# A change to a kernel

A Trainium2 kernel in raw Bass. Each change is traced through the code before it is run; then its result is given, and at the end why.

## The inputs

From the reference program:

~~~python
D_MODEL = 2048
BATCH = 1
SEQ = 256
DEPTH = 1
DEC_BATCH = 1
DEC_SEQ = 32
PAST_LEN = 256
CHUNK = 64
Q_BLOCK = 128
ROPE_THETA = 500000.0
EPS = 1e-6
A_HEADS = 8
A_KV_HEADS = 2
A_HEAD_DIM = 128
A_ROT = A_HEAD_DIM // 4
A_WIDTH = A_HEADS * A_HEAD_DIM
IDX_HEADS = 16
IDX_DIM = 64
IDX_ROT = IDX_DIM // 4
TOPK_MAX = 256
B_HEADS = 8
Q_LORA = 512
KV_LORA = 512
NOPE_DIM = 128
ROPE_DIM = 64
V_DIM = 128
B_WIDTH = B_HEADS * V_DIM
SPLIT_SIZES = (A_WIDTH, A_KV_HEADS * A_HEAD_DIM, A_KV_HEADS * A_HEAD_DIM, A_WIDTH,
               IDX_HEADS * IDX_DIM, IDX_DIM, IDX_HEADS,
               Q_LORA, KV_LORA, ROPE_DIM, B_WIDTH, 2 * D_MODEL)
PROJ_WIDTH = sum(SPLIT_SIZES)
kernel_name = 'dsa_mla_gated_hybrid_stream_step'
_drawn_inputs = setup_inputs
def setup_inputs(seed: int = 0) -> dict:
    key = jax.random.key(seed)
    ks = jax.random.split(key, 20)
    f32 = jnp.float32
    nrm = lambda k, shape, s: jax.random.normal(k, shape, f32) * s
    return {
        'x_prompt': nrm(ks[0], (BATCH, SEQ, D_MODEL), 1.0),
        'x_sample': nrm(ks[1], (DEC_BATCH, DEC_SEQ, D_MODEL), 1.0),
        'cache_a_k': nrm(ks[2], (DEPTH, DEC_BATCH, PAST_LEN, A_KV_HEADS, A_HEAD_DIM), 1.0),
        'cache_a_v': nrm(ks[3], (DEPTH, DEC_BATCH, PAST_LEN, A_KV_HEADS, A_HEAD_DIM), 1.0),
        'cache_idx_k': nrm(ks[4], (DEPTH, DEC_BATCH, PAST_LEN, IDX_DIM), 1.0),
        'cache_mla_ckv': nrm(ks[5], (DEPTH, DEC_BATCH, PAST_LEN, KV_LORA), 1.0),
        'cache_mla_krope': nrm(ks[6], (DEPTH, DEC_BATCH, PAST_LEN, ROPE_DIM), 1.0),
        'norm_g': 1.0 + nrm(ks[7], (DEPTH, D_MODEL), 0.01),
        'w_in': nrm(ks[8], (DEPTH, D_MODEL, PROJ_WIDTH), D_MODEL ** -0.5),
        'w_uq': nrm(ks[9], (DEPTH, Q_LORA, B_HEADS, NOPE_DIM + ROPE_DIM), Q_LORA ** -0.5),
        'q_norm_g': 1.0 + nrm(ks[10], (DEPTH, Q_LORA), 0.01),
        'kv_norm_g': 1.0 + nrm(ks[11], (DEPTH, KV_LORA), 0.01),
        'w_uk': nrm(ks[12], (DEPTH, KV_LORA, B_HEADS, NOPE_DIM), KV_LORA ** -0.5),
        'w_uv': nrm(ks[13], (DEPTH, KV_LORA, B_HEADS, V_DIM), KV_LORA ** -0.5),
        'w_o_a': nrm(ks[14], (DEPTH, A_WIDTH, D_MODEL), A_WIDTH ** -0.5),
        'w_o_b': nrm(ks[15], (DEPTH, B_WIDTH, D_MODEL), B_WIDTH ** -0.5),
        'w_out': nrm(ks[16], (DEPTH, D_MODEL, D_MODEL), D_MODEL ** -0.5),
        'final_g': 1.0 + nrm(ks[17], (D_MODEL,), 0.01),
    }
def setup_inputs(seed=0):
    import zlib
    import numpy as np
    out = dict(_drawn_inputs(seed))
    spreads = {}
    factors = {'cache_mla_krope': 3.687,
     'norm_g': 5.558,
     'q_norm_g': 8.0,
     'kv_norm_g': 5.511,
     'final_g': 5.651}
    for name, (base, spread) in spreads.items():
        noise = np.random.default_rng([zlib.crc32(name.encode()), seed]).standard_normal(out[name].shape)
        drawn = base * np.exp(spread * noise) if base else spread * noise
        out[name] = __import__('jax').numpy.asarray(drawn.astype(out[name].dtype))
    for name, factor in factors.items():
        out[name] = (out[name] * factor).astype(out[name].dtype)
    return out
~~~

## The kernel

This version passes the check below. Parts that the changes do not touch are left out, as marked.

~~~python
from contextlib import ExitStack
import numpy as np
import concourse.bass as bass
from concourse import mybir
F32 = mybir.dt.float32
F32R = mybir.dt.float32r
ALU = mybir.AluOpType
ACT = mybir.ActivationFunctionType
AX_X = mybir.AxisListType.X
P = 128
D_MODEL = 2048
SEQ, DEC, PAST = 256, 32, 256
NTOK = DEC + SEQ
NKEY = PAST + NTOK
CHUNK = 64
# ... lines 16 to 19 left out
IDX_HEADS, IDX_DIM = 16, 64
B_HEADS, NOPE, ROPE = 8, 128, 64
LORA = 512
KD = D_MODEL // P
KL = LORA // P
KH = KD // 2
TOPK_PROMPT = SEQ // 4
TOPK_SAMPLE = (PAST + DEC) // 4
NEG = -1e30
TAKEN = -3e38
A_SCALE = A_DIM ** -0.5
# ... lines 31 to 39 stand in the diff
OUT_BANKS = ((4, 5, 6), (0, 1, 7))
LAST_HALVES = ((slice(0, 256), 7), (slice(256, 512), 2))
RAW = 4
G_SMALL, G_IQ, G_AK, G_AV, G_CQ, G_AQ, G_FILL_A, G_FILL_B, G_MG, G_GATE, G_END = 0, 1, 5, 6, 7, 11, 15, 19, 23, 31, 39
STEP_AK = 2 * G_AK
# ... lines 45 to 64 left out
PIECE = KH // 2
# ... lines 66 to 70 left out
def small_cols(k, n):
    first = 1024 * (k % KH // QUARTER) + P * (k % QUARTER)
# ... lines 73 to 76 left out
class Tally:
    def __init__(self, sem):
        self.sem, self.n, self.it, self.per = sem, 0, None, 0
    def add(self, ins):
# ... lines 81 to 86 left out
        self.it, self.per, self.start = it, per, self.n
    def leave(self, turns):
        assert self.n - self.start == self.per, (self.n - self.start, self.per)
        self.n, self.it = self.start + self.per * turns, None
# ... lines 91 to 103 left out
UNITS = attention_units()
N_A = sum(u[0] == "A" for u in UNITS)
KEYS = [(0, PAST + DEC), (PROMPT, P), (PROMPT, 2 * P)]
KEY_TILES = [[(0, P, 0), (P, P, 1), (2 * P, DEC, 2)], [(0, P, 3)], [(0, P, 3), (P, P, 4)]]
# ... lines 108 to 121 left out
SWAP_16 = [(i + 16) % 32 for i in range(32)]
SWAP_8 = [(i + 8) % 16 if i < 16 else i for i in range(32)]
def hybrid_layer(nc, d):
# ... lines 125 to 134 left out
    with ctx:
        def sem(name):
            return ctx.enter_context(nc.semaphore(name))
        def at(name, shape, offset, dtype=F32):
# ... lines 139 to 149 left out
        (norm_g, x_hi, x_lo, small_t, raw, w_hi, w_lo, ident, ones, rope_tab, lora_g, small_u, x_rstd, o_base) = row(
            -(-nc.sbuf_base // 64) * 64,
            ("norm_g_sb", [P, KD]), ("x_hi", [P, KD, NTOK], F32R), ("x_lo", [P, KD, NTOK], F32R), ("small_t", [P, 16]),
            ("raw", [P, RAW, 2048]),
            ("w_hi", [P, 2, 2048], F32R), ("w_lo", [P, 2, 2048], F32R), ("ident_sb", [P, P]), ("ones", [P, P]),
            ("rope_sb", [P, 6, NTOK]), ("lora_g", [P, 2, KL]), ("small_u", [P, 12]),
# ... lines 156 to 158 left out
        o_t, arena = at("o_t", [P, 16, NTOK], o_base)
        z_stage, z_shuf, z_cos, sq_z, lat_var, lat_r, _ = row(
# ... lines 161 to 166 left out
        kr_t, _ = at("kr_t", [P, 2, NKEY], arena)
        x_t, _ = at("x_t", [P, KD, NTOK], at_y)
        x_sq, x_ss, x_var, x_root, w_iw, w_iwg, d_end = row(at_x, ("x_sq", [P, KD, NTOK]), ("x_ss", [P, NTOK]), ("x_var", [P, NTOK]),
# ... lines 170 to 172 left out
        probs_a, probs_ta, aq_t, ka_t, va_past, kv_tok, work, at_l = row(
# ... lines 174 to 182 left out
        iq_t, _ = at("iq_t", [P, 8, NTOK], at_f)
        lora_z, _ = at("lora_z", [P, 2, KL, NTOK], at_f)
        ik_t, ik_z, kr_swap, iw_q, _ = row(at_x, ("ik_t", [P, NKEY]), ("ik_z", [P, NTOK]), ("kr_swap", [P, NTOK]),
                                           ("iw_q", [P, NTOK]))
        ckv_hi, ckv_lo, _ = row(at_x, ("ckv_hi", [P, KL, NKEY], F32R), ("ckv_lo", [P, KL, NKEY], F32R))
        probs_b, probs_tb, p_end = row(at_x, ("probs_b", [P, AHEAD + 1, PAST + DEC]), ("probs_tb", [P, 2, 3, P]))
        assert p_end <= at_f - 32 * NTOK
        qn_t, kb_t, qr_z, at_v = row(
# ... lines 191 to 202 left out
        og_hi, gate_t, gate_x, y_a, y_b, _ = row(
# ... lines 204 to 210 left out
        m_s, _ = at("m_s", [P, KD, DEC], arena)
        ps = ctx.enter_context(nc.psum_tensor("ps", [P, 8, 512], F32))
# ... lines 213 to 218 stand in the diff
        raw_landed = [sem(f"raw_landed{i}") for i in range(RAW)]
        hi_done, lo_done, step_done = sem("hi_done"), sem("lo_done"), sem("step_done")
        pair_read, stage_used = sem("pair_read"), sem("stage_used")
        x_landed = [sem(f"x_landed{i}") for i in range(len(PARTS))]
        small_landed = [sem(f"small_landed{i}") for i in range(len(PARTS))]
        hi_begun, lo_begun = sem("hi_begun"), sem("lo_begun")
        halves_cleared = sem("halves_cleared")
        rope_landed, lora_g_landed = sem("rope_landed"), sem("lora_g_landed")
        consts_landed, past_landed, va_landed = sem("consts_landed"), sem("past_landed"), sem("va_landed")
        ckv_past_landed, res_landed, fg_landed = sem("ckv_past_landed"), sem("res_landed"), sem("fg_landed")
        xsq_done, xss_done, xsum_ready, xvar_done, xroot_done = (
            sem(n) for n in ("xsq_done", "xss_done", "xsum_ready", "xvar_done", "xroot_done"))
        xhi_done, xlo_done = sem("xhi_done"), sem("xlo_done")
        small_copied, roped, tr_ready, tr_copied = (sem(n) for n in ("small_copied", "roped", "tr_ready", "tr_copied"))
# ... lines 233 to 235 left out
        lat_hi, lat_lo, past_lat_hi, past_lat_lo, tok_ready, tok_copied = (
            sem(n) for n in ("lat_hi", "lat_lo", "past_lat_hi", "past_lat_lo", "tok_ready",
                             "tok_copied"))
# ... lines 239 to 243 left out
        pt_ready, pt_copied, o_ready, o_copied = (sem(n) for n in ("pt_ready", "pt_copied", "o_ready", "o_copied"))
        uq_ready, uq_copied, q_roped = sem("uq_ready"), sem("uq_copied"), sem("q_roped")
        qabs_ready, qabs_copied, qat_ready, qa_hi_done, qa_lo_done = (
            sem(n) for n in ("qabs_ready", "qabs_copied", "qat_ready", "qa_hi_done", "qa_lo_done"))
        ckv_old_landed, oabs_ready, oabs_copied, oabs_turned = (
            sem(n) for n in ("ckv_old_landed", "oabs_ready", "oabs_copied", "oabs_turned"))
        uk_ready, uk_copied, uv_ready, uv_copied = (sem(n) for n in ("uk_ready", "uk_copied", "uv_ready", "uv_copied"))
        gate_ready, gate_used, gated_hi_done, gated_lo_done = (
            sem(n) for n in ("gate_ready", "gate_used", "gated_hi_done", "gated_lo_done"))
        y_read, m_done, merge_done = sem("y_read"), sem("m_done"), sem("merge_done")
        raw_read, rows_ready, h_added, h_squared, h_ready = (
# ... lines 255 to 261 stand in the diff
        cos_done, selected, masks_copied = sem("cos_done"), sem("selected"), sem("masks_copied")
        dve_self = sem("dve_self")
        kv_out, ckv_out, y_out = sem("kv_out"), sem("ckv_out"), sem("y_out")
        block = ctx.enter_context(nc.Block())
        def landed(step, it=0):
            return 16 * (step // RAW + 1) - (16 if step % RAW < 2 else 0) + 16 * it
        @block.sync
        def _(sp):
            for i, (k0, n) in enumerate(PARTS):
                dst = raw[:, k0 // KH, small_cols(k0, n)].rearrange("p (k n) -> p k n", k=n)
                sp.dma_start(dst, d["w_small"][:, k0:k0 + n, :]).then_inc(small_landed[i], 16)
                sp.dma_start(x_t[:, k0:k0 + n, :], d["x_t"][:, k0:k0 + n, :]).then_inc(x_landed[i], 16)
            def load(step, src, it=0, part=slice(0, 2048)):
# ... lines 275 to 280 left out
                dst = raw[:, step % RAW, part].rearrange("p (k n) -> p k n", k=src.shape[1])
# ... lines 282 to 287 left out
            for j in range(8):
# ... lines 289 to 291 left out
                if j == 0:
                    for p, done in enumerate((first_landed, raw_landed[2])):
                        dst = raw[:, 2, 1024 * p:1024 * p + 1024].rearrange("p (k n) -> p k n", k=PIECE)
# ... lines 295 to 326 left out
            for tt, part, parts, by_act, count in ((1, 0, 2, True, 1), (1, 1, 2, False, 1), (0, 0, 2, True, 2),
                                                   (2, 0, 4, False, 2), (2, 1, 4, True, 3),
                                                   (2, 2, 4, False, 3), (2, 3, 4, True, 4), (0, 1, 2, False, 0)):
                (t0, n) = TOK[tt]
                if by_act:
                    sp.wait_ge(h_ready_act, count)
                elif count == 0:
                    sp.wait_ge(h_ready_pool, 1)
# ... lines 335 to 341 stand in the diff
        def _(pool):
            pool.memset(ones[:], 1.0).then_inc(ones_set, 1)
            pool.memset(w_iwg[:], 0.0).then_inc(iw_cleared, 1)
# ... lines 345 to 351 left out
            pool.dma_start(rope_tab[:], d["rope_tab"].rearrange("c p t -> p c t")).then_inc(rope_landed, 16)
            for b, name in enumerate(("q_norm_g", "kv_norm_g")):
                pool.dma_start(lora_g[:, b, :], d[name]).then_inc(lora_g_landed, 16)
            pool.dma_start(ident[:], d["ident"]).then_inc(ident_landed, 16)
            pool.dma_start(sel[:], d["sel"]).then_inc(ident_landed, 16)
            for half in range(2):
                pool.dma_start(kr_t[64 * half:64 * half + 64, half, 0:PAST], d["cache_mla_krope"]).then_inc(past_landed, 16)
            pool.wait_ge(xss_done, 1)
            pool.wait_ge(xlo_done, KD)
# ... lines 361 to 367 stand in the diff
                pool.dma_start(ik_t[64 * half:64 * half + 64, 0:PAST], d["cache_idx_k"]).then_inc(past_landed, 16)
            pool.dma_start(ka_t[:, :, 0:PAST], d["cache_a_k"]).then_inc(past_landed, 16)
# ... lines 370 to 385 stand in the diff
            pool.dma_start(d["new_a_k"], ka_t[:, :, NEW:NKEY]).then_inc(kv_out, 16)
            pool.wait_ge(tr_copied, 4)
# ... lines 388 to 390 left out
            def add_squares(b):
                pool.wait_ge(sq_done, b + 1)
                for n in (2, 1):
                    if n == 1:
                        pool.wait_ge(sq_added, 2 * b + 1)
                    pool.tensor_tensor(sq_z[:, 0:n, :], sq_z[:, 0:n, :], sq_z[:, n:2 * n, :], ALU.add).then_inc(sq_added, 1)
# ... lines 397 to 403 stand in the diff
            for group in range(G_AQ, G_FILL_A):
                cosine(group)
                if group == G_AQ + 2:
                    pool.wait_ge(selected, 1)
                    for q in range(1, 4):
                        pool.tensor_copy(work[DEC * q:DEC * q + DEC, 0, :], work[0:DEC, 0, :]).then_inc(masks_copied, 1)
                        pool.wait_ge(masks_copied, q)
            pool.wait_ge(selected, 3)
# ... lines 412 to 415 left out
            pool.dma_start(d["new_ckv"], lora_z[:, 1, :, :]).then_inc(ckv_out, 16)
# ... lines 417 to 423 stand in the diff
            pool.wait_ge(h_rstd, 1)
            pool.wait_ge(h_weighted, 1)
            pool.tensor_scalar(h_tok[0:DEC, 0, 1024:2048], h_tok[0:DEC, 0, 1024:2048], rstd[0:DEC, 0:1], None, ALU.mult)\
# ... lines 427 to 431 left out
        def _(pe):
            def three(out, hi, lo, x_h, x_l, first, last):
                nc.tensor.matmul(out, hi, x_h, start=first, stop=False)
                nc.tensor.matmul(out, hi, x_l, start=False, stop=False)
                return nc.tensor.matmul(out, lo, x_h, start=False, stop=last)
            def weights(step, k):
                cols = 1536 if STEP_UQ <= step < STEP_UKT else 2048
# ... lines 439 to 448 stand in the diff
                    pe.wait_ge(lo_done, 2 * (step + RAW * it) + p + 1)
                    ks = range(PIECE * p, PIECE * p + PIECE)
                    tile_part(step, group, half, 0, ks, x_h, x_l)
                    tile_part(step, group, half, 1, ks, x_h, x_l).then_inc(step_done, 1)
            def fill(first_group, part):
                for i in part:
                    group, piece, m, k = first_group + i // (4 * KH), i // KH % 4, i // PIECE % 2, i % PIECE
                    half, p = piece // 2, piece % 2
                    if i % (4 * KH) == 0:
                        pe.wait_ge(pair_read, group - 1)
# ... lines 459 to 477 left out
            def head_weights(parts):
                pe.wait_ge(iw_weighted, 1)
                for i in parts:
                    pe.wait_ge(x_landed[i], 16)
# ... lines 482 to 488 stand in the diff
                if k and k % QUARTER == 0:
                    head_weights({4: (0, 1), 8: (2, 3), 12: (4, 5)}[k])
                half = k // KH
# ... lines 492 to 496 left out
                hi, lo = (w[:, half, small_cols(k, 1)] for w in (w_hi, w_lo))
# ... lines 498 to 500 left out
            w_in_group(G_IQ)
            pe.wait_ge(xss_done, 1)
            nc.tensor.matmul(ps[:, 6, 0:NTOK], ones[:], x_ss[:], start=True, stop=True).then_inc(xsum_ready, 1)
            for g in range(G_IQ + 1, G_AK):
# ... lines 505 to 510 stand in the diff
            last.then_inc(tr_ready, 1)
            for i in range(IDX_PIECES):
                fill(G_AK, range(i * KH, (i + 1) * KH))
                if i == 1:
# ... lines 515 to 520 stand in the diff
                        pe.wait_ge(relu_done, u - 2)
                    (t0, n), (k0, nk) = TOK[tt], KEYS[tt]
# ... lines 523 to 547 left out
            w_in_group(G_AQ)
            sums_of_squares(1)
            for g in range(1, 4):
                w_in_group(G_AQ + g)
# ... lines 552 to 558 stand in the diff
                (t0, n), (k0, nk), bank = TOK[kind], KEYS[kind], 4 + u % 2
                if u >= 2:
                    pe.wait_ge(scores_read if UNITS[u - 2][0] == "A" else p_ready, u - 1)
                if branch == "B" and kind == 0:
# ... lines 563 to 586 left out
            def values(u):
                branch, kind, h = UNITS[u]
# ... lines 589 to 591 left out
                tiles = KEY_TILES[kind]
# ... lines 593 to 632 left out
            for j in range(4):
                step = STEP_UQ + j
                pe.wait_ge(lo_done, 2 * step + 2)
                hi, lo = weights(step, KL)
                for i in range(3):
# ... lines 638 to 640 left out
                    if n == 2:
                        pe.wait_ge(pair_read, G_FILL_B)
# ... lines 643 to 647 left out
            for j in range(2):
                step = STEP_UKT + j
# ... lines 650 to 656 stand in the diff
                pe.wait_ge(qabs_copied, 2)
                for j in range(2):
                    for k in range(KL):
                        last = nc.tensor.transpose(ps[:, 6 + j, k * P:(k + 1) * P], q_abs[:, j, k * P:(k + 1) * P], ident[:])
                    last.then_inc(qat_ready, 1)
            prompt = slice(PROMPT, PROMPT + SEQ)
            for h in range(B_HEADS):
# ... lines 664 to 670 left out
                hi, lo = weights(step, KL)
# ... lines 672 to 678 left out
            for n in range(4):
# ... lines 680 to 683 left out
                hi, lo = weights(step, KL)
# ... lines 685 to 712 left out
            def branch_out(step, group, b, it=0):
# ... lines 714 to 717 left out
                hi, lo = weights(step, KH)
# ... lines 719 to 733 left out
            def rows_out(b, s, p, tt, cols=slice(0, 512), bank=None):
                step, (t0, n) = STEP_OUT + 4 * b + s, TOK[tt]
                hi, lo = (w[:, :, cols] for w in weights(step, 4))
# ... lines 737 to 779 left out
        def _(act):
# ... lines 781 to 791 left out
            def to_stage(group):
                act.wait_ge(step_done, 2 * steps_of(group) + 4)
                if group == G_SMALL:
                    nc.scalar.copy(z_stage[:, 0, 0, :], small)
                    nc.scalar.copy(z_stage[0:ROPE, 0, 1, :], small[ROPE:2 * ROPE, :]).then_inc(pair_read, 1)
                    return
                if group == G_AQ:
                    act.wait_ge(pair_read, G_AQ)
                if group >= G_AQ:
# ... lines 801 to 807 stand in the diff
            nc.scalar.activation(root[:, 3:4], ones[:, 0:1], ACT.Ln)
            for i, (k0, n) in enumerate(PARTS):
# ... lines 810 to 855 left out
            for g in range(G_CQ, G_AQ):
# ... lines 857 to 868 left out
                if g == G_CQ + 2:
# ... lines 870 to 872 left out
                    for c in range(2):
                        cols = slice(2 * c, 2 * c + 2)
                        nc.scalar.copy(ckv_hi[:, cols, 0:PAST], ckv_past[:, cols, :]).then_inc(past_lat_hi, 1)
                if g in (G_CQ + 1, G_CQ + 3):
                    act.wait_ge(pair_read, g + 1)
                    if b == 1:
                        act.wait_ge(sumsq_ready, 1)
                    nc.scalar.activation(sq_z[:], lora_z[:, b, :, :], ACT.Square).then_inc(sq_done, 1)
            for g in range(G_AQ, G_FILL_A):
                split_hi(2 * g + 2)
# ... lines 883 to 889 stand in the diff
                    act.wait_ge(lat_var_done, 1)
                    nc.scalar.activation(lat_r[:], lat_var[:], ACT.Ln).then_inc(lat_root_done, 1)
# ... lines 892 to 894 left out
            nc.scalar.copy(ckv_tok[0:DEC, 0, :], ps[0:DEC, 4, :]).then_inc(tok_copied, 1)
            def exponentials(u):
                branch, kind, _ = UNITS[u]
                nk = KEYS[kind][1]
                act.wait_ge(neg_ready, u + 1)
                if branch == "A":
                    dst = src = probs_a[:, u % 3, 0:nk]
                else:
                    act.wait_ge(pt_ready, u - 2)
                    act.wait_ge(scores_ready, N_A + 2)
                    dst, src = probs_b[:, u % 3, 0:nk], ps[:, 4 + u % 2, 0:nk]
# ... lines 906 to 908 left out
            def copy_turned(u):
# ... lines 910 to 912 left out
                tiles = KEY_TILES[UNITS[u][1]]
# ... lines 914 to 921 left out
            def merge_tanh(group, it=0):
                act.wait_ge(pair_read, group + 1 + 2 * it)
                tiles = merge_g[:, bass.ds(it * 4 + merge_tile(group), 2), :]
# ... lines 925 to 934 left out
            def attention(first, end, group, filled):
                def part(turn):
# ... lines 937 to 1067 left out
        def _(dve):
            own = Tally(dve_self)
            def settled(ins):
                dve.wait_ge(dve_self, own.add(ins))
# ... lines 1072 to 1111 left out
            nc.vector.tensor_tensor(x_ss[:], x_sq[:, 0, :], x_sq[:, KH, :], ALU.add).then_inc(xss_done, 1)
# ... lines 1113 to 1120 left out
            refine(x_rstd[:, 0, :], x_var[:], x_root[:])
            dve.wait_ge(rope_landed, 16)
# ... lines 1123 to 1130 stand in the diff
                    dve.wait_ge(pair_read, group)
# ... lines 1132 to 1156 stand in the diff
            settled(nc.vector.tensor_tensor(z_cos[0:ROPE, 1, :], zk, rope_tab[0:ROPE, 4, :], ALU.mult))
            dve.wait_ge(small_copied, 2)
            settled(nc.vector.tensor_tensor(z_shuf[0:ROPE, 1, :], kr_swap[0:ROPE, :], rope_tab[0:ROPE, 5, :], ALU.mult))
            nc.vector.sem_inc(stage_used, 1)
# ... lines 1161 to 1171 stand in the diff
            begun = set()
            for i in range(IDX_PIECES):
                piece_lo(2 * STEP_AK + 4 + i)
# ... lines 1175 to 1181 stand in the diff
                    n, nk = TOK[tt][1] if tt else P, KEYS[tt][1]
                    for j, h in enumerate(heads if tt else heads[:1]):
                        r, s = relu_ring[0:n, u % 4, j * nk:(j + 1) * nk], score[0:n, tt, 0:nk]
                        w = iw_tok[0:n, tt, h:h + 1] if tt else iw_four[:, 2 * (h // 8) + h % 2:2 * (h // 8) + h % 2 + 1]
                        if tt not in begun:
                            ins = nc.vector.tensor_scalar(s, r, w, None, ALU.mult)
                            begun.add(tt)
                        else:
                            ins = nc.vector.scalar_tensor_tensor(out=s, in0=r, scalar=w, in1=s, op0=ALU.mult,
# ... lines 1191 to 1193 left out
                    ins.then_inc(idx_added, 1)
# ... lines 1195 to 1197 left out
            def take_eight(tt, r):
                n, nk = TOK[tt][1], KEYS[tt][1]
                src = score if r == 0 else work
                settled(nc.vector.max(top8[0:n, 0, :], src[0:n, tt, 0:nk]))
                settled(nc.vector.match_replace(work[0:n, tt, 0:nk], top8[0:n, 0, :], src[0:n, tt, 0:nk], TAKEN))
            def selection(tt):
# ... lines 1204 to 1210 stand in the diff
            rounds = [(1, r) for r in range(TOPK_PROMPT // 8)] + [(2, r) for r in range(TOPK_PROMPT // 8)] \
                + [(0, r) for r in range(TOPK_SAMPLE // 8)]
            def take_rounds(i):
                n_steps = 9
                for tt, r in rounds[i * len(rounds) // n_steps:(i + 1) * len(rounds) // n_steps]:
                    if (tt, r) == (0, 0):
                        for c in range(1, 4):
                            dve.wait_ge(quarters_moved, c)
# ... lines 1219 to 1227 left out
            for i in range(2, STEP_FILL_A - STEP_CQ):
# ... lines 1229 to 1231 left out
                if g == G_AQ and half == 1:
                    for b in range(2):
                        dve.wait_ge(sumsq_ready, b + 1)
                        last = nc.vector.tensor_scalar(lat_var[:, b, :], ps[:, 4 + b, 0:NTOK], 1.0 / LORA, EPS, ALU.mult,
                                                       ALU.add)
                    last.then_inc(lat_var_done, 1)
                if half == 1 and g < G_AQ:
# ... lines 1239 to 1245 stand in the diff
                        cols = slice(2 * b, 2 * b + 2)
                        nc.vector.tensor_tensor(ckv_lo[:, cols, 0:PAST], ckv_past[:, cols, :], ckv_hi[:, cols, 0:PAST].bitcast(F32), ALU.subtract).then_inc(past_lat_lo, 1)
                if g == G_AQ + 2 and half == 0:
# ... lines 1249 to 1260 left out
            def cq_low():
                dve.wait_ge(lat_hi, 1)
                nc.vector.tensor_tensor(cq_lo[:], lora_z[:, 0, :, :], cq_hi[:].bitcast(F32), ALU.subtract)\
# ... lines 1264 to 1271 stand in the diff
                dve.wait_ge(scores_ready, u + 1)
                if branch == "A":
                    if u == 0:
                        dve.wait_ge(selected, 3)
# ... lines 1276 to 1295 left out
            def copy_out(u):
                branch, kind, h = UNITS[u]
                t0, n = TOK[kind]
                base = 0 if branch == "A" else 8
                out = ps[:, 7, 0:P]
                dve.wait_ge(o_ready, u + 1)
# ... lines 1302 to 1308 stand in the diff
            def after(group, part):
                for i in part:
                    if i % KH == KH - 1:
                        q = 2 * steps_of(group) + i // KH + 4
                        piece_lo(q + 4 if q >= 2 * STEP_UVR else q)
                    if i % (4 * KH) == 4 * KH - 1:
                        if group == G_FILL_A:
                            dve.wait_ge(lat_lo, 2)
# ... lines 1317 to 1351 left out
            shape = [P, 4, NTOK]
# ... lines 1353 to 1377 left out
            for half in range(2):
                split_lo(STEP_GATE + half)
# ... lines 1380 to 1386 stand in the diff
            def gated(group, it=0):
                dve.wait_ge(gate_ready, group - G_GATE + 1 + 2 * it)
                t, x = gate_t[:, group % 2, :, :], gate_x[:, group % 2, :, :]
                nc.vector.scalar_tensor_tensor(out=t, in0=t, scalar=1.0, in1=x, op0=ALU.add, op1=ALU.mult)\
# ... lines 1391 to 1394 left out
            def gated_lo(group, it=0):
                dve.wait_ge(gated_hi_done, group - G_GATE + 1 + 2 * it)
                tiles = bass.ds(it * 4 + 2 * (group - G_GATE), 2)
# ... lines 1398 to 1421 left out
            def merge_b(j, it=0):
                dve.wait_ge(step_done, 2 * (STEP_Y + 2 * j + 2 + RAW * it))
                tiles = bass.ds(it * 4 + 2 * j, 2)
                nc.vector.scalar_tensor_tensor(out=y_b[:], in0=merge_g[:, bass.ds(it * 4 + 16 + 2 * j, 2), :],
                                               scalar=1.0, in1=ps[:, 0:2, 0:NTOK], op0=ALU.add, op1=ALU.mult)\
# ... lines 1427 to 1433 stand in the diff
                dve.wait_ge(m_done, j + 1 + 2 * it)
# ... lines 1435 to 1517 left out
            nc.vector.tensor_scalar(v, h_ss[:, 2, 4:5], 1.0 / D_MODEL, ss[:, 2:3], ALU.mult, ALU.add).then_inc(h_var_done, 1)
# ... lines 1519 to 1521 left out
            settled(nc.vector.tensor_scalar(t, t, -0.5, 1.5, ALU.mult, ALU.add))
            nc.vector.tensor_tensor(r, r, t, ALU.mult).then_inc(h_rstd, 1)
            dve.wait_ge(h_rstd, 2)
            dve.wait_ge(h_weighted, 2)
# ... lines 1526 to 1532 stand in the diff
        freq = (np.float32(ROPE_THETA) ** (-np.arange(half, dtype=np.float32) * np.float32(2.0 / rot))).astype(np.float32)
        angle = (freq[:, None] * pos[None, :]).astype(np.float32)
        tables[2 * kind] = 1.0
# ... lines 1536 to 1546 left out
def kernel(**inputs):
# ... lines 1548 to 1555 left out
    arrays = {f"in_{k}": np.ascontiguousarray(np.asarray(inputs[k]).reshape(s)) for k, s in flat.items()}
    uq = arrays["in_w_uq"].reshape(LORA, 4, 2, NOPE + ROPE)
    arrays["in_w_uq"] = np.concatenate([uq[..., :NOPE].reshape(LORA, 4, -1), uq[..., NOPE:].reshape(LORA, 4, -1)],
# ... lines 1559 to 1565 stand in the diff
    arrays["in_w_small"] = np.ascontiguousarray(first.reshape(KD, P, P).transpose(1, 0, 2))
    head_weights = w[:, COL_IW:COL_IW + IDX_HEADS]
    arrays["in_w_iw"] = np.ascontiguousarray(head_weights.reshape(KD, P, IDX_HEADS).transpose(1, 0, 2))
    arrays["in_sel"] = np.ascontiguousarray(np.tile(np.eye(32, IDX_HEADS, dtype=np.float32), (4, 1)))
# ... lines 1570 to 1580 left out
    for name, shape in OUTPUTS:
        d[name] = nc.dram_tensor(f"out_{name}", shape, F32, kind="ExternalOutput").ap()
    hybrid_layer(nc, d)
    got = run_bass_kernel_spmd(nc, [arrays], core_ids=[0]).results[0]
    def rows_of(name, part):
        if name == "new_a_v":
            value = got[f"out_{name}_{part}"]
# ... lines 1588 to 1594 stand in the diff
~~~

## The check

Each version is built for the chip and then run in the instruction-level simulator with its race detector on. The run must end, and the outputs must be finite and agree with the reference within bounds. A version can fail by a data race, a semaphore race, a deadlock, NaN or inf, wrong values, a read of memory that it has not written, or a refusal by the build. The simulator fills memory that was never written with NaN and refuses most reads of bytes that still belong to an earlier tile. The race detector takes semaphore waits and drains, with what follows from them, as order. Queue order serves between TensorE's matmuls and transposes, except in the row-tile case below; on another engine it does not order a compute instruction's write after an earlier compute instruction's read, whatever the distance. It also counts as data races, when nothing orders them, two engines on one PSUM bank and 32-partition quadrant, reads included; two matmuls from different row tiles of one tiling mode into one bank and quadrant; and two Pool instructions in which different Q7 cores both read or both write the same 16 partitions, the cores being counted from each operand's start partition. A wait on an engine's compute instruction covers its earlier compute instructions. Most reads of SBUF or PSUM bytes last written under another tensor's name are refused, padding included.

## Change 1, to the kernel above

~~~diff
--- before.py
+++ after.py
@@ -31,9 +31,11 @@
 B_SCALE = (NOPE + ROPE) ** -0.5
 COL_AQ, COL_AK, COL_AV, COL_AGATE, COL_IQ, COL_IK, COL_IW, COL_CQ, COL_CKV, COL_KR, COL_BGATE, COL_MG, PROJ = (
     0, 1024, 1280, 1536, 2560, 3584, 3648, 3664, 4176, 4688, 4752, 5776, 9872)
-TOK = [(0, DEC), (DEC, P), (DEC + P, P)]
+TOK = [(SEQ, DEC), (0, P), (P, P)]
 NEW = PAST
 PROMPT = PAST + DEC
+ORDERED = [(PAST + DEC, 0, SEQ), (PAST, SEQ, DEC)]
+ASKED = slice(CHUNK, NTOK)
 QUARTER = KD // 4
 PARTS = [(0, 2), (2, 2), (4, 2), (6, 2), (8, 4), (12, 4)]
 WARM = 10
@@ -213,6 +215,8 @@
         small = ps[:, 4, 0:NTOK]
         def pair(n):
             return ps[:, 2 * (n % 2):2 * (n % 2) + 2, 0:NTOK]
+        def tokens_of(group):
+            return ASKED if G_IQ <= group < G_AK else slice(0, NTOK)
         def z_slot(group):
             slot = group % 4 if group < G_AK else group % 2
             return z_stage[:, slot, :, :] if slot < 2 else sq_z[:, 2 * slot - 4:2 * slot - 2, :]
@@ -255,7 +259,7 @@
             sem(n) for n in ("raw_read", "rows_ready", "h_added", "h_squared", "h_ready"))
         h_var_done, h_root_done = sem("h_var_done"), sem("h_root_done")
         pads_cleared, probs_padded, sq_added = sem("pads_cleared"), sem("probs_padded"), sem("sq_added")
-        quarters_moved = sem("quarters_moved")
+        quarters_moved, unasked_cleared = sem("quarters_moved"), sem("unasked_cleared")
         iw_landed, iw_cleared, iw_weighted, iw_ready, first_landed = (
             sem(n) for n in ("iw_landed", "iw_cleared", "iw_weighted", "iw_ready", "first_landed"))
         ident_landed, idx_out = sem("ident_landed"), sem("idx_out")
@@ -335,7 +339,7 @@
                 else:
                     sp.wait_ge(h_ready, count)
                 cols = slice(part * D_MODEL // parts, (part + 1) * D_MODEL // parts)
-                dst = d["y_sample"] if tt == 0 else d["y_prompt"][t0 - DEC:t0 - DEC + n, :]
+                dst = d["y_sample"] if tt == 0 else d["y_prompt"][t0:t0 + n, :]
                 sp.dma_start(dst[:, cols], h_tok[0:n, tt, cols]).then_inc(y_out, 16)
             sp.wait_ge(y_out, 8 * 16)
         @block.gpsimd
@@ -361,7 +365,9 @@
             pool.wait_ge(iw_ready, 3)
             for half in range(2):
                 pool.memset(kr_t[64 * (1 - half):64 * (1 - half) + 64, half, :], 0.0).then_inc(halves_cleared, 1)
+            pool.memset(iw_q[:, 0:CHUNK], 0.0).then_inc(unasked_cleared, 1)
             pool.wait_ge(halves_cleared, 2)
+            pool.wait_ge(unasked_cleared, 1)
             for a, b in ((32, 64), (64, P)):
                 pool.memset(kv_tok[a:b, 0, :], 0.0).then_inc(pads_cleared, 1)
             for half in range(2):
@@ -370,16 +376,19 @@
             pool.dma_start(va_past[:], rows(d["cache_a_v"], 2)).then_inc(va_landed, 16)
             pool.dma_start(ckv_past[:], d["ckv_t"]).then_inc(ckv_past_landed, 16)
             def cosine(group):
-                kind = 1 if group < G_AK else 0
+                kind, t = 1 if group < G_AK else 0, tokens_of(group)
+                shape = [P, 2, t.stop - t.start]
                 pool.wait_ge(pair_read, group + 1)
                 pool.wait_ge(roped, roped_by(group) - 1)
-                pool.tensor_tensor(z_cos[:], z_slot(group), rope_tab[:, 2 * kind:2 * kind + 1, :].broadcast_to([P, 2, NTOK]),
-                                   ALU.mult).then_inc(cos_done, 1)
+                pool.tensor_tensor(z_cos[:, :, t], z_slot(group)[:, :, t],
+                                   rope_tab[:, 2 * kind:2 * kind + 1, t].broadcast_to(shape), ALU.mult)\
+                    .then_inc(cos_done, 1)
                 pool.wait_ge(cos_done, rotated_before(group))
             pool.wait_ge(pads_cleared, 2)
             for group in range(G_IQ, G_AK + 1):
                 cosine(group)
                 if group == G_IQ:
+                    pool.memset(iq_t[:, :, 0:CHUNK], 0.0).then_inc(unasked_cleared, 1)
                     pool.dma_start(d["new_idx_k"], ik_z[0:IDX_DIM, :]).then_inc(idx_out, 16)
                     pool.dma_start(d["new_krope"], kr_t[0:ROPE, 0, NEW:NKEY]).then_inc(kv_out, 16)
             pool.wait_ge(roped, roped_by(G_AK))
@@ -397,7 +406,7 @@
             pool.wait_ge(pads_cleared, 4)
             add_squares(0)
             for tt, (t0, n) in enumerate(TOK):
-                dst = d["new_a_v_sample"] if tt == 0 else d["new_a_v_prompt"][t0 - DEC:t0 - DEC + n, :]
+                dst = d["new_a_v_sample"] if tt == 0 else d["new_a_v_prompt"][t0:t0 + n, :]
                 pool.dma_start(dst, kv_tok[0:n, tt, 256:512]).then_inc(kv_out, 16)
             add_squares(1)
             pool.wait_ge(sq_added, 4)
@@ -417,7 +426,7 @@
             pool.dma_start(ckv_old[:], rows(d["cache_mla_ckv"], 2)).then_inc(ckv_old_landed, 16)
             pool.wait_ge(m_done, 8)
             for tt, (t0, n) in enumerate(TOK):
-                src = d["x_sample"] if tt == 0 else d["x_prompt"][t0 - DEC:t0 - DEC + n, :]
+                src = d["x_sample"] if tt == 0 else d["x_prompt"][t0:t0 + n, :]
                 pool.dma_start(h_tok[0:n, tt, :], src).then_inc(res_landed, 16)
             pool.dma_start(final_g[:], d["final_g"].rearrange("(a n) -> a n", a=1).partition_broadcast(P))\
                 .then_inc(fg_landed, 16)
@@ -439,10 +448,10 @@
                 return [w[:, step % 2, 0:cols].rearrange("p (k n) -> p k n", k=k) for w in (w_hi, w_lo)]
             def tile_part(step, group, half, m, ks, x_h, x_l):
                 hi, lo = weights(step, KH)
-                cols = slice(m * P, (m + 1) * P)
+                cols, t = slice(m * P, (m + 1) * P), tokens_of(group)
                 for k in ks:
-                    last = three(pair(group)[:, m, :], hi[:, k, cols], lo[:, k, cols], x_h[:, KH * half + k, :],
-                                 x_l[:, KH * half + k, :], half == 0 and k == 0, half == 1 and k == KH - 1)
+                    last = three(pair(group)[:, m, t], hi[:, k, cols], lo[:, k, cols], x_h[:, KH * half + k, t],
+                                 x_l[:, KH * half + k, t], half == 0 and k == 0, half == 1 and k == KH - 1)
                 return last
             def half_group(step, group, half, x_h, x_l, it=0):
                 for p in range(2):
@@ -482,7 +491,7 @@
                     k0, n = PARTS[i]
                     for k in range(k0, k0 + n):
                         c = 32 * (k % 4)
-                        last = nc.tensor.matmul(ps[c:c + 32, 5, 0:NTOK], w_iwg[:, k, :], x_t[:, k, :], start=k < 4,
+                        last = nc.tensor.matmul(ps[c:c + 32, 5, ASKED], w_iwg[:, k, :], x_t[:, k, ASKED], start=k < 4,
                                                 stop=k >= KD - 4)
                 last.then_inc(iw_ready, 1)
             for k in range(KD):
@@ -505,6 +514,7 @@
                 w_in_group(g)
             pe.wait_ge(ident_landed, 32)
             pe.wait_ge(roped, 2)
+            pe.wait_ge(unasked_cleared, 1)
             for tt, (t0, n) in enumerate(TOK):
                 last = nc.tensor.matmul(ps[0:n, 6, tt * IDX_HEADS:(tt + 1) * IDX_HEADS], iw_q[:, t0:t0 + n], sel[:],
                                         start=True, stop=True)
@@ -515,6 +525,7 @@
                     pe.wait_ge(tr_copied, 1)
                     pe.wait_ge(past_landed, 5 * 16)
                     pe.wait_ge(roped, 2 + G_AK - G_IQ)
+                    pe.wait_ge(unasked_cleared, 2)
                 for u in units_after(i)[::2]:
                     tt, heads = IDX_UNITS[u]
                     if u >= 4:
@@ -552,7 +563,7 @@
             pe.wait_ge(lat_normed, 2 * KL)
             pe.wait_ge(past_lat_lo, 2)
             for k in range(KL):
-                last = nc.tensor.transpose(ps[0:DEC, 4, k * P:(k + 1) * P], lora_z[:, 1, k, 0:DEC], ident[:])
+                last = nc.tensor.transpose(ps[0:DEC, 4, k * P:(k + 1) * P], lora_z[:, 1, k, SEQ:NTOK], ident[:])
             last.then_inc(tok_ready, 1)
             def scores(u):
                 branch, kind, h = UNITS[u]
@@ -650,7 +661,7 @@
                 pe.wait_ge(raw_landed[step % RAW], landed(step))
                 turned = raw[:, step % RAW, :].rearrange("p (h n) -> p h n", h=4)
                 for i in range(4):
-                    last = nc.tensor.matmul(ps[DEC * i:DEC * i + DEC, 4 + j, :], qn_t[:, 4 * j + i, 0:DEC], turned[:, i, :],
+                    last = nc.tensor.matmul(ps[DEC * i:DEC * i + DEC, 4 + j, :], qn_t[:, 4 * j + i, SEQ:NTOK], turned[:, i, :],
                                             start=True, stop=True)
                 last.then_inc(qabs_ready, 1)
             def turn_q_abs():
@@ -801,7 +812,8 @@
                     act.wait_ge(stage_used, max(rotated_before(group) - 1, G_AK + 1))
                 elif group >= G_IQ + 3:
                     act.wait_ge(stage_used, group - 3)
-                nc.scalar.copy(z_slot(group), pair(group)).then_inc(pair_read, 1)
+                t = tokens_of(group)
+                nc.scalar.copy(z_slot(group)[:, :, t], pair(group)[:, :, t]).then_inc(pair_read, 1)
             act.dma_start(norm_g[:], d["norm_g"]).then_inc(consts_landed, 16)
             act.dma_start(w_iw[:], d["w_iw"]).then_inc(iw_landed, 16)
             act.wait_ge(ones_set, 1)
@@ -883,7 +895,9 @@
                 if g == G_FILL_A - 1:
                     act.wait_ge(lat_normed, 2 * KL)
                     nc.scalar.copy(cq_hi[:], lora_z[:, 0, :, :]).then_inc(lat_hi, 1)
-                    nc.scalar.copy(ckv_hi[:, :, NEW:NKEY], lora_z[:, 1, :, :]).then_inc(lat_hi, 1)
+                    for to, t0, n in ORDERED:
+                        last = nc.scalar.copy(ckv_hi[:, :, to:to + n], lora_z[:, 1, :, t0:t0 + n])
+                    last.then_inc(lat_hi, 1)
                 split_hi(2 * g + 3)
                 to_stage(g)
                 if g == G_AQ:
@@ -1123,8 +1137,8 @@
             settled(nc.vector.tensor_tensor(rope_tab[:, 0:4, :], rope_tab[:, 0:4, :],
                                             x_rstd[:].broadcast_to([P, 4, NTOK]), ALU.mult))
             piece_lo(13)
-            def table(i, like):
-                return rope_tab[:, i:i + 1, :].broadcast_to(like)
+            def table(i, like, t=slice(0, NTOK)):
+                return rope_tab[:, i:i + 1, t].broadcast_to(like)
             def scaled(dst, src, group, it=0):
                 dve.wait_ge(step_done, 2 * (steps_of(group) + 2 + RAW * it))
                 if isinstance(it, int) and group in (G_AV, G_FILL_A):
@@ -1132,25 +1146,29 @@
                 nc.vector.tensor_tensor(dst, src, x_rstd[:].broadcast_to([P, 2, NTOK]), ALU.mult).then_inc(pair_read, 1)
             def merge_scaled(group, it=0):
                 scaled(merge_g[:, bass.ds(it * 4 + merge_tile(group), 2), :], pair(group), group, it)
-            def rotate(group, dst, kind, mask):
-                shape = [P, 2, NTOK]
+            def rotate(group, parts, kind, mask):
+                t = tokens_of(group)
+                shape, shuf = [P, 2, t.stop - t.start], z_shuf[:, :, t]
                 dve.wait_ge(pair_read, group + 1)
-                z = z_slot(group)
-                settled(nc.vector.stream_shuffle(z_shuf[:], z, mask))
-                settled(nc.vector.tensor_tensor(z_shuf[:], z_shuf[:], table(2 * kind + 1, shape), ALU.mult))
+                settled(nc.vector.stream_shuffle(shuf, z_slot(group)[:, :, t], mask))
+                settled(nc.vector.tensor_tensor(shuf, shuf, table(2 * kind + 1, shape, t), ALU.mult))
                 dve.wait_ge(cos_done, rotated_before(group))
                 nc.vector.sem_inc(stage_used, 1)
-                nc.vector.tensor_tensor(dst, z_cos[:], z_shuf[:], ALU.add).then_inc(roped, 1)
+                for dst, part in parts:
+                    last = nc.vector.tensor_tensor(dst, z_cos[:, :, part], z_shuf[:, :, part], ALU.add)
+                last.then_inc(roped, 1)
                 dve.wait_ge(roped, roped_by(group))
             dve.wait_ge(halves_cleared, 2)
             dve.wait_ge(pair_read, 1)
             z, zk = z_stage[:, 0, 0, :], z_stage[0:ROPE, 0, 1, :]
             settled(nc.vector.stream_shuffle(z_shuf[0:64, 0, :], z[0:64, :], SWAP_8))
             dve.wait_ge(iw_ready, 3)
-            settled(nc.vector.tensor_tensor(iw_q[:], ps[:, 5, 0:NTOK], x_rstd[:, 0, :], ALU.mult))
+            settled(nc.vector.tensor_tensor(iw_q[:, ASKED], ps[:, 5, ASKED], x_rstd[:, 0, ASKED], ALU.mult))
             settled(nc.vector.tensor_tensor(z_cos[0:64, 0, :], z[0:64, :], rope_tab[0:64, 2, :], ALU.mult))
             settled(nc.vector.tensor_tensor(z_shuf[0:64, 0, :], z_shuf[0:64, 0, :], rope_tab[0:64, 3, :], ALU.mult))
-            settled(nc.vector.tensor_tensor(ik_z[0:64, :], z_cos[0:64, 0, :], z_shuf[0:64, 0, :], ALU.add))
+            for to, t0, n in ORDERED:
+                settled(nc.vector.tensor_tensor(ik_z[0:64, to - NEW:to - NEW + n], z_cos[0:64, 0, t0:t0 + n],
+                                                z_shuf[0:64, 0, t0:t0 + n], ALU.add))
             piece_lo(14)
             for half in range(2):
                 settled(nc.vector.tensor_copy(ik_t[64 * half:64 * half + 64, NEW:NKEY], ik_z[0:64, :]))
@@ -1161,11 +1179,12 @@
             settled(nc.vector.tensor_tensor(z_cos[0:ROPE, 1, :], z_cos[0:ROPE, 1, :], z_shuf[0:ROPE, 1, :], ALU.add))
             piece_lo(15)
             for half in range(2):
-                settled(nc.vector.tensor_tensor(kr_t[64 * half:64 * half + 64, half, NEW:NKEY], z_cos[0:ROPE, 1, :],
-                                                x_rstd[0:ROPE, 0, :], ALU.mult))
+                for to, t0, n in ORDERED:
+                    settled(nc.vector.tensor_tensor(kr_t[64 * half:64 * half + 64, half, to:to + n],
+                                                    z_cos[0:ROPE, 1, t0:t0 + n], x_rstd[0:ROPE, 0, t0:t0 + n], ALU.mult))
             nc.vector.sem_inc(roped, 2)
             for g, pieces in ((G_IQ, (16,)), (G_IQ + 1, (17, 18)), (G_IQ + 2, range(19, 24)), (G_IQ + 3, ())):
-                rotate(g, iq_t[:, 2 * (g - G_IQ):2 * (g - G_IQ) + 2, :], 1, SWAP_8)
+                rotate(g, [(iq_t[:, 2 * (g - G_IQ):2 * (g - G_IQ) + 2, ASKED], ASKED)], 1, SWAP_8)
                 for q in pieces:
                     piece_lo(q)
             dve.wait_ge(tr_copied, 1)
@@ -1175,7 +1194,7 @@
                 if i == 7:
                     scaled(z_slot(G_AV), pair(G_AV), G_AV)
                 if i == 4:
-                    rotate(G_AK, ka_t[:, :, NEW:NKEY], 0, SWAP_16)
+                    rotate(G_AK, [(ka_t[:, :, to:to + n], slice(t0, t0 + n)) for to, t0, n in ORDERED], 0, SWAP_16)
                 for u in units_after(i):
                     tt, heads = IDX_UNITS[u]
                     dve.wait_ge(relu_done, u + 1)
@@ -1204,7 +1223,11 @@
                 n, nk = TOK[tt][1], KEYS[tt][1]
                 w = work[0:n, tt, 0:nk]
                 settled(nc.vector.tensor_tensor(w, w, score[0:n, tt, 0:nk], ALU.not_equal))
-                nc.vector.tensor_scalar(w, w, -1.0, -NEG, ALU.add, ALU.mult).then_inc(selected, 1)
+                last = nc.vector.tensor_scalar(w, w, -1.0, -NEG, ALU.add, ALU.mult)
+                if tt == 1:
+                    settled(last)
+                    last = nc.vector.memset(work[0:CHUNK, 1, 0:CHUNK], 0.0)
+                last.then_inc(selected, 1)
             def clear_pads(probs_t):
                 for a, b in ((32, 64), (64, P)):
                     nc.vector.memset(probs_t[a:b, :, 2, :], 0.0).then_inc(probs_padded, 1)
@@ -1239,7 +1262,7 @@
                     scaled(lat_tiles[:, 2 * (g - G_CQ):2 * (g - G_CQ) + 2, :], pair(g), g)
                 take_rounds(i - 2)
                 if g >= G_AQ and half == 1:
-                    rotate(g, aq_t[:, 2 * (g - G_AQ):2 * (g - G_AQ) + 2, :], 0, SWAP_16)
+                    rotate(g, [(aq_t[:, 2 * (g - G_AQ):2 * (g - G_AQ) + 2, :], slice(0, NTOK))], 0, SWAP_16)
                 if g == G_CQ + 3 and half == 0:
                     for b in range(2):
                         dve.wait_ge(past_lat_hi, b + 1)
@@ -1264,8 +1287,10 @@
                     .then_inc(lat_lo, 1)
             def ckv_low():
                 dve.wait_ge(lat_hi, 2)
-                nc.vector.tensor_tensor(ckv_lo[:, :, NEW:NKEY], lora_z[:, 1, :, :], ckv_hi[:, :, NEW:NKEY].bitcast(F32),
-                                        ALU.subtract).then_inc(lat_lo, 1)
+                for to, t0, n in ORDERED:
+                    last = nc.vector.tensor_tensor(ckv_lo[:, :, to:to + n], lora_z[:, 1, :, t0:t0 + n],
+                                                   ckv_hi[:, :, to:to + n].bitcast(F32), ALU.subtract)
+                last.then_inc(lat_lo, 1)
             def row_max(u):
                 branch, kind, _ = UNITS[u]
                 nk, bank, i = KEYS[kind][1], 4 + u % 2, u % 3
@@ -1302,7 +1327,7 @@
                 if branch == "B" and kind == 0:
                     ins = nc.vector.tensor_copy(o_lat[:, h, :, :], ps[:, 7, :].rearrange("p (k q) -> p k q", k=KL))
                 elif kind == 0:
-                    ins = nc.vector.tensor_copy(o_t[:, 4 * h:4 * h + 4, 0:DEC], out.rearrange("p (h t) -> p h t", h=4))
+                    ins = nc.vector.tensor_copy(o_t[:, 4 * h:4 * h + 4, SEQ:NTOK], out.rearrange("p (h t) -> p h t", h=4))
                 else:
                     ins = nc.vector.tensor_copy(o_t[:, base + h, t0:t0 + n], out)
                 ins.then_inc(o_copied, 1)
@@ -1380,7 +1405,7 @@
             merge_scaled(G_GATE - 1)
             dve.wait_ge(oabs_turned, 1)
             for j in range(2):
-                nc.vector.tensor_copy(o_t[:, 8 + 4 * j:12 + 4 * j, 0:DEC],
+                nc.vector.tensor_copy(o_t[:, 8 + 4 * j:12 + 4 * j, SEQ:NTOK],
                                       ps[:, 6, j * P:(j + 1) * P].rearrange("p (h t) -> p h t", h=4))
             def gate_scaled(group, it=0):
                 scaled(gate_x[:, group % 2, :, :], pair(group), group, it)
@@ -1427,7 +1452,7 @@
                     .then_inc(y_read, 1)
                 dve.wait_ge(y_read, 2 * j + 2 + 4 * it)
                 settled(nc.vector.tensor_tensor(y_a[:], y_a[:], y_b[:], ALU.add))
-                nc.vector.tensor_copy(m_s[:, tiles, :], y_a[:, :, 0:DEC])
+                nc.vector.tensor_copy(m_s[:, tiles, :], y_a[:, :, SEQ:NTOK])
                 settled(nc.vector.tensor_copy(m_hi[:, tiles, :], y_a[:]))
                 nc.vector.tensor_tensor(m_lo[:, tiles, :], y_a[:], m_hi[:, tiles, :].bitcast(F32),
                                         ALU.subtract).then_inc(m_done, 1)
@@ -1526,7 +1551,7 @@
             for part in (0, 2):
                 normalise_out(2, part, 4)
 def rope_tables():
-    pos = np.concatenate([PAST + np.arange(DEC), np.arange(SEQ)]).astype(np.float32)
+    pos = np.concatenate([np.arange(SEQ), PAST + np.arange(DEC)]).astype(np.float32)
     tables = np.zeros((6, P, NTOK), np.float32)
     for kind, (width, rot) in enumerate(((A_DIM, A_DIM // 4), (IDX_DIM, IDX_DIM // 4), (ROPE, ROPE))):
         half = rot // 2
@@ -1559,7 +1584,7 @@
                                        axis=2).reshape(LORA, -1)
     for name in ("norm_g", "q_norm_g", "kv_norm_g"):
         arrays[f"in_{name}"] = np.ascontiguousarray(arrays[f"in_{name}"].reshape(-1, P).T)
-    both = np.concatenate([arrays["in_x_sample"], arrays["in_x_prompt"]], axis=0)
+    both = np.concatenate([arrays["in_x_prompt"], arrays["in_x_sample"]], axis=0)
     arrays["in_x_t"] = np.ascontiguousarray(both.T.reshape(KD, P, NTOK).transpose(1, 0, 2))
     w = arrays["in_w_in"]
     first = np.concatenate([w[:, COL_IK:COL_IK + IDX_DIM], w[:, COL_KR:COL_KR + ROPE]], axis=1)
@@ -1588,7 +1613,8 @@
         else:
             value = got[f"out_{name}"].reshape(-1, NTOK) if name in ("new_idx_k", "new_krope") else \
                 got[f"out_{name}"].transpose(1, 0, 2).reshape(-1, NTOK)
-            value = value.T[0:DEC] if part == "sample" else value.T[DEC:NTOK]
+            first = (0 if part == "prompt" else SEQ) if name == "new_ckv" else (0 if part == "sample" else DEC)
+            value = value.T[first:first + (DEC if part == "sample" else SEQ)]
         return np.ascontiguousarray(value).reshape(1, 1, -1, *SHAPES[name])
     return (got["out_y_prompt"].reshape(1, SEQ, D_MODEL), got["out_y_sample"].reshape(1, DEC, D_MODEL)) + tuple(
         rows_of(name, part) for part in ("prompt", "sample") for name in SHAPES)
~~~

### Trace

1. Hunks in order.
- `TOK` becomes prompt first (columns 0..255), sample last (256..287); new `ORDERED`, `ASKED = 64:288`.
- `tokens_of`: groups 1..4 use `ASKED`.
- New semaphore `unasked_cleared`.
- SP `y_prompt` rows `t0:t0+n`.
- Pool: memset `iw_q[:, 0:64]`, then a wait `unasked_cleared >= 1`.
- `cosine` on slice `t`; memset `iq_t[:, :, 0:64]` after `cosine(G_IQ)`.
- Pool DMA rows for `new_a_v_prompt` and `x_prompt`.
- PE: `tile_part` on `t`; `head_weights` into `ps[.., 5, ASKED]`; waits on `unasked_cleared` 1 and 2; transpose and q_abs read `SEQ:NTOK`.
- ACT: `to_stage` on `t`; `ckv_hi` in two copies.
- DVE: `table` and `rotate` with parts; `iw_q[:, ASKED]`; `ik_z`, `kr_t`, `ka_t`, `ckv_lo` by `ORDERED`; memset in `selection(1)`; `o_t` and `m_s` read or written at `SEQ:NTOK`.
- Host: rope positions, `x_t` order, `rows_of`.

2. Layout. `ORDERED` = (288, 0, 256), (256, 256, 32). Prompt tokens 0..255 go to key columns 288..543, and sample tokens 256..287 go to key columns 256..287. `NKEY` is 544, so both fit, and `KEYS` (0..287 and 288 onward) keeps its meaning. In `ik_z`, `to - NEW` gives 32..287 for the prompt and 0..31 for the sample, the old order, copied to `ik_t[:, 256:544]`. On the host, `new_idx_k`, `new_krope` and `new_a_k` come from key-ordered buffers: sample first = 0, prompt first = 32. `new_ckv` comes from token-ordered `lora_z`: prompt 0, sample 256. The new `first` expression gives exactly these. `TOK[1]` writes rows 0:128 and `TOK[2]` rows 128:256. The indices agree.

3. `unasked_cleared`. Pool increments once, waits for 1 itself, and increments a second time much later. The second increment therefore follows the first in a fixed order. PE's wait for 1 is met first by the `iw_q` memset, and its wait for 2 only by both. Could Pool never reach the second memset? It comes after `cosine(1)`, which waits on `pair_read >= 2`, a wait the code already had, and PE's wait for 2 stands after all `w_in_group(1..4)`. There is no cycle.

4. Memset of `iw_q[:, 0:64]`. `iw_q` lies at `at_x` plus 2176 + 1152 + 1152 = 4480 bytes, over `x_sq` (`[P, 16, 288]` from `at_x`). Earlier readers of those bytes are DVE's sums over `x_sq`. The last printed one is `tensor_tensor(x_ss, x_sq[:, 0], x_sq[:, KH]).then_inc(xss_done, 1)`, and Pool has `wait_ge(xss_done, 1)` before the memset, which covers DVE's earlier instructions. DVE writes only columns 64..287, disjoint from the memset. PE reads `iw_q[:, 0:128]` for tt=1 after `roped >= 2` and `unasked_cleared >= 1`, so all columns are written under the name `iw_q`. The next Pool compute instruction, the `kv_tok` memset starting at partition 32, follows `halves_cleared >= 2` and `unasked_cleared >= 1`. The `kr_t` memset just before it (half 1, partitions 0..63) starts at partition 0, as this memset does. The half 0 memset of `kr_t` starts at partition 64 and carries no wait before the `iw_q` memset.

5. That last point bears on the Q7 rule, with cores counted from each operand's start partition.
- Memset half 0 writes partitions 64..127, counted as cores 0..3.
- Memset half 1 writes partitions 0..63, cores 0..3. These two are disjoint, which is why the passing code needs no wait between them.
- The new `pool.memset(iw_q[:, 0:CHUNK], 0.0)` starts at partition 0 and spans 128, so partitions 64..127 are written by cores 4..7.

Partitions 64..79 are thus written by core 0 in the half 0 memset and by core 4 in the new one, and likewise 80..95 by cores 1 and 5, through 112..127 by cores 3 and 7.

6. Is there an order between these two instructions? The lines after the change read: the loop of two `kr_t` memsets, then the `iw_q` memset, then `pool.wait_ge(halves_cleared, 2)`. The wait on `halves_cleared` comes after the new memset, not before it. The Trainium skill, GPSIMD Engine Reference, warns that consecutive Pool instructions are no barrier between Q7 cores: a core starts the next instruction while others are still writing the previous one. The check counts two Pool instructions in which different cores both write the same 16 partitions as a data race, and its wording names partitions, not bytes. The passing code bears this reading out: it waits `halves_cleared >= 2` before the `kv_tok` memsets on another tensor, and `pads_cleared >= 2` before `cosine`. The change adds `unasked_cleared >= 1` after the memset for the same reason, but nothing stands before it. The pair is unordered on every schedule, a race by that rule.

7. Memset of `iq_t[:, :, 0:64]`. The preceding `cosine(1)` ends in `wait_ge(cos_done, ...)`, and the following `cosine(2)` starts at partition 0 over 128 partitions, with the same core mapping. DVE writes only `ASKED` columns of `iq_t`. What held `at_f` earlier is decided in lines left out. PE reads after `unasked_cleared >= 2`. No fault shows in the printed lines.

8. PSUM. `pair(group)[:, m, 64:288]` is started with `start` at half 0, k 0, and ACT copies the same columns. In `head_weights` and the `iw_q` product, bank 5 is written and read on `ASKED` only. The slots of `z_slot` for groups 1..4 are written and read on 64:288 by `to_stage`, `cosine` and `rotate`. Group 5 uses slot 1 at full width, and is written in full first. No unwritten column is read.

9. Split instructions. In `rotate(G_AK)` two DVE adds write disjoint ranges of `ka_t`; the increment sits on the last and covers the first. `ckv_hi` and `ckv_lo` follow the same pattern, so `lat_hi`, `lat_lo` and `roped` keep their counts. The extra `settled` calls lie outside the dynamic loops, and `Tally` counts them.

10. Values. Tokens 0..63 get zero index scores. They see 64 keys of chunk 0 and `TOPK_PROMPT` is 64, so all are selected; `memset(work[0:64, 1, 0:64], 0.0)` sets that mask, after `settled(last)` orders it behind the `tensor_scalar`. Masking of columns 64..127 for those rows is done in lines left out.

11. Weighing. The index moves, the counts and the PSUM ranges close. The one fault found is the `iw_q` memset issued with no wait after the `kr_t` memset that starts at partition 64, with different Q7 cores writing partitions 64..127. It comes early in Pool's stream, before anything that Pool does in steps 7 to 10, and does not depend on timing. The forecast is a data race.

Verdict before the run: it fails with a data race (chance of passing: 14 in 100).

### Result

The version failed with a data race.

~~~text
RaceCondition: Serialization hazard (Pool instruction with Q7 core 0 writing SBUF partitions 64-79 then Pool instruction with Q7 core 4 writing SBUF partitions 64-79): the earlier instruction is Pool instruction #16 and engine Pool is only synchronized with Pool instructions through #8 when the current instruction issues; two Q7 cores both reading, or both writing, the same 16 SBUF partitions at the same time can corrupt data and hang the Pool engine (seen on trn2 hardware). Make the Pool engine wait for the earlier instruction's completion before it issues the current one.
Earlier instruction:
I-676 :  PL Memset wait:S[iw_ready]>=3 out=[dt.float32@kr_t_70_set+69632:[[1088, 64], [1, 544]]] mode=Const constant=0  update:S[halves_cleared]++1
Current instruction:
I-678 :  PL Memset out=[dt.float32@iw_q_100_set:[[288, 128], [1, 64]]] mode=Const constant=0  update:S[unasked_cleared]++1
~~~

## Trying a fix

Steps 5 and 6 found it: I-676 is the half 0 `kr_t` memset, core 0 on partitions 64-79, I-678 the `iw_q` memset, core 4 there. Pool is synchronized only through #8, not #16. The existing `halves_cleared` wait must precede I-678.

~~~diff
--- before.py
+++ after.py
@@ -366,6 +366,6 @@
             for half in range(2):
                 pool.memset(kr_t[64 * (1 - half):64 * (1 - half) + 64, half, :], 0.0).then_inc(halves_cleared, 1)
+            pool.wait_ge(halves_cleared, 2)
             pool.memset(iw_q[:, 0:CHUNK], 0.0).then_inc(unasked_cleared, 1)
-            pool.wait_ge(halves_cleared, 2)
             pool.wait_ge(unasked_cleared, 1)
             for a, b in ((32, 64), (64, P)):
~~~

Both `kr_t` memsets complete before the `iw_q` memset issues, and `unasked_cleared >= 1` still stands before the `kv_tok` memsets. The `iq_t` memset shares the core mapping of the `cosine` calls around it. No count or space changes, and the moved wait depends only on earlier Pool work. The remaining risk is a second fault in the reordered columns or in lines left out, which the early stop would have hidden. Chance of passing: 84 in 100.

The patched version passed the check.

The pass confirms that waiting for both `kr_t` memsets before the `iw_q` memset closes the race; nothing later fails in the check, though the patched version was not run on a chip. The patch cures the fault and keeps the change whole. It gives up the overlap of the `iw_q` memset with the `kr_t` memsets. After `pool.wait_ge(pads_cleared, 2)` was another place for that memset, untested; `pool.wait_ge(unasked_cleared, 1)` could not stay in its old place, since there it would wait for an increment not yet issued.

## Why change 1 failed

The deciding rule comes from the check's statement and the message: two different Q7 cores may not write the same 16 partitions unordered, whatever the tensors. In the kernel before the change the two `kr_t` memsets covered disjoint partitions, and the wait on `halves_cleared` preceded the `kv_tok` memsets.

The message says such overlap can corrupt data and hang Pool on trn2. The Trainium skill, GPSIMD Engine Reference, confirms that consecutive Pool instructions are no barrier. This kernel was not run on a chip.

The trace in hindsight. The forecast of a data race was right, and steps 5 and 6 decided it. The message settles step 6's reading that the rule counts partitions and not bytes, since `kr_t` and `iw_q` share no bytes. Steps 7 and 10 rested on left-out lines (the earlier holder of `at_f`, the masking of columns 64..127); the patched version passed, so the check found no fault there. Step 6 cited the skill page for the missing barrier only; the core counting came from the check's statement.

To carry over. When a Pool instruction is added, compare its start partition with that of each earlier Pool instruction not yet waited on. If both write, or both read, the same 16 partitions with different cores by that count, a completion wait or an explicit drain must stand before the new one, even on different tensors; one placed after it does not serve.
